# Two-branch block: bidirectional gated linear attention, windowed pooling, gating, final normalisation

A Trainium2 kernel in Tile, and a series of changes to it. Each change is traced through the code, then its result is given.

The kernel normalises and modulates 1024 latent and 256 context tokens, and keeps the transposed activations as hi/lo float32r pairs so that most projection products take three matmuls. For each of four heads it projects q, k and v, applies rotary factors and log-sigmoid gates, builds chunk scores level by level in `A`, and carries forward and backward states between 128-token chunks. Much of the pooling branch and most later projections use seven-product block multiplications, with intermediate results staged in DRAM; a gated output projection, residual and normalisation finish the work. TensorE writes PSUM banks, ScalarE and VectorE drain them, GpSimd does the `pow` steps, and loads and stores are issued on the sync queue. Tile inserts the semaphores, and the slot counts in `BUFS` and `BANKS` decide when a tile of a tag can first be written.

## The inputs

The reference program's inputs, by name, type and shape:

~~~text
x: float32 [1, 1024, 1024]
c: float32 [1, 1024]
ctx: float32 [1, 256, 1024]
c_ctx: float32 [1024]
w_mod: float32 [1, 1024, 3072]
b_mod: float32 [1, 3072]
norm_g: float32 [1, 1024]
w_in: float32 [1, 1024, 7200]
w_gate_up_f: float32 [1, 16, 512]
b_gate_f: float32 [1, 512]
w_gate_up_b: float32 [1, 16, 512]
b_gate_b: float32 [1, 512]
gla_norm_g: float32 [1, 256]
w_pool: float32 [1, 4, 256, 256]
pool_scale: float32 [1, 1024]
w_branch_a: float32 [1, 1024, 1024]
w_branch_b: float32 [1, 1024, 1024]
w_out: float32 [1, 1024, 1024]
final_norm_g: float32 [1024]
~~~

## The kernel

This version passes the check below.

~~~python
from contextlib import ExitStack, nullcontext
import numpy as np
import concourse.bass as bass
import concourse.tile as tile
from concourse import mybir
from concourse._compat import with_exitstack
F32 = mybir.dt.float32
F32R = mybir.dt.float32r
U8 = mybir.dt.uint8
AF = mybir.ActivationFunctionType
ALU = mybir.AluOpType
P = 128
D = 1024
KT = D // P
L = 1024
LC = 256
NH = 4
HALF = 512
CPH = HALF // P
INV_NORM = 1.0 / 16.0
EPS = 1e-6
LEVELS = (64, 32, 16, 8, 4, 2, 1)
WINDOWS = (2, 4, 8, 16)
PAD = 8
O_Q, O_K, O_V, O_ZA, O_LR, O_UB, O_ZB, O_GA, O_GB = 0, 512, 1024, 2048, 3072, 3104, 4128, 5152, 6176
R_C, R_CC, R_BSH, R_BSC, R_NG, R_PS, R_BF, R_BB, R_GG, N_ROWS = 0, 8, 16, 24, 32, 40, 48, 52, 56, 58
C_ID, C_ONE, C_M, C_CNT, N_CONST = 0, 128, 256, 258, 284
BUFS = dict(h=32, wr=2, wh=4, wl=4, z=2, t8=1, lr=5, s2=8, sw=2, v=8, qk=8, bx=1, A=2, kt=2, S=6, S0=4, on=1,
            dec=4, r2=4)
BANKS = dict(pj=3, sc=2, o=1, st=1, tr=1)
@with_exitstack
def hybrid_kernel(ctx: ExitStack, tc: tile.TileContext, x, ctx_in, rows, w_mod, b_gate_row,
                  w_in, w_up_f, w_up_b, w_pool, w_a, w_b, w_out, fin_g, consts, masks, rope, out):
    nc = tc.nc
    sb = ctx.enter_context(tc.tile_pool(name="sb", bufs=1))
    ps = ctx.enter_context(tc.tile_pool(name="ps", bufs=1, space=bass.MemoryType.PSUM))
    dr = ctx.enter_context(tc.tile_pool(name="dr", bufs=1, space=bass.MemoryType.DRAM))
    n_tiles = [0]
    def T(tag, shape, dt=F32):
        n_tiles[0] += 1
        return sb.tile(shape, dt, name=f"{tag}_{n_tiles[0]}", tag=tag, bufs=BUFS[tag])
    def PT(tag):
        n_tiles[0] += 1
        return ps.tile([P, HALF], F32, name=f"p{tag}_{n_tiles[0]}", tag=tag, bufs=BANKS[tag])
    def const(name, shape, dt=F32):
        return sb.tile(shape, dt, name=name)
    def act(out, in_, func=AF.Copy, **kw):
        return nc.scalar.activation(out, in_, func, **kw)
    def tt(out, a, b, op):
        return nc.vector.tensor_tensor(out=out, in0=a, in1=b, op=op)
    def ts(out, a, s1, op0, s2=None, op1=None):
        if op1 is None:
            return nc.vector.tensor_scalar(out=out, in0=a, scalar1=s1, scalar2=None, op0=op0)
        return nc.vector.tensor_scalar(out=out, in0=a, scalar1=s1, scalar2=s2, op0=op0, op1=op1)
    def stt(out, a, s, b, op0, op1):
        return nc.vector.scalar_tensor_tensor(out=out, in0=a, scalar=s, in1=b, op0=op0, op1=op1)
    def mm(out, lhsT, rhs, start, stop):
        return nc.tensor.matmul(out, lhsT=lhsT, rhs=rhs, start=start, stop=stop)
    def load(out, in_):
        return nc.sync.dma_start(out=out, in_=in_)
    def split(hi, lo, src):
        act(hi, src)
        tt(lo, src, hi.bitcast(F32), ALU.subtract)
    def chunks(ap, n=P):
        return ap.rearrange("p (c n) -> p c n", n=n)
    cst = const("cst", [P, N_CONST])
    load(cst, consts)
    ident = cst[:, C_ID:C_ID + P]
    ones = cst[:, C_ONE:C_ONE + P]
    m_lo = cst[:, C_M:C_M + 1]
    m_sgn = cst[:, C_M + 1:C_M + 2]
    rows_sb = T("on", [N_ROWS, P])
    load(rows_sb, rows)
    cols = const("cols", [P, N_ROWS])
    pcol = PT("tr")
    nc.tensor.transpose(pcol[:, :N_ROWS], rows_sb, ident[:N_ROWS, :N_ROWS])
    silc = const("silc", [P, KT, 2])
    act(silc.rearrange("p k s -> p s k"), chunks(pcol[:, R_C:R_C + 16], KT), AF.Silu)
    act(cols, pcol[:, :N_ROWS])
    b1 = const("b1", [P, KT])
    ts(b1, cols[:, R_BSC:R_BSC + KT], 1.0, ALU.add)
    mhalf = const("mhalf", [P, 1])
    nc.vector.memset(mhalf, -0.5)
    msk = const("msk", [P, len(LEVELS), P], U8)
    pow_in = const("pow_in", [P, 10])
    rstd0 = const("rstd0", [P, 10])
    ssq = const("ssq", [P, 10, 2])
    junk = T("A", [P, HALF])
    xs = [None] * 10
    def load_x(t):
        tag = "S0" if t < 2 else "v" if t < 6 else "qk"
        loaded.append(t)
        src = ctx_in[t * P:(t + 1) * P] if t < 2 else x[(t - 2) * P:(t - 1) * P]
        xs[t] = [T(tag, [P, HALF]) for dh in range(2)]
        for dh in range(2):
            load(xs[t][dh], src[:, dh * HALF:(dh + 1) * HALF])
    def normalise(t):
        for dh in range(2):
            act(junk, xs[t][dh], AF.Square, accum_out=ssq[:, t, dh:dh + 1])
        tt(pow_in[:, t:t + 1], ssq[:, t, 0:1], ssq[:, t, 1:2], ALU.add)
        ts(pow_in[:, t:t + 1], pow_in[:, t:t + 1], 1.0 / D, ALU.mult, EPS, ALU.add)
        nc.gpsimd.tensor_tensor(out=rstd0[:, t:t + 1], in0=pow_in[:, t:t + 1], in1=mhalf, op=ALU.pow)
        for dh in range(2):
            ts(xs[t][dh], xs[t][dh], rstd0[:, t:t + 1], ALU.mult)
    def low_rank_weights():
        wraw = T("wr", [P, KT, 32])
        load(wraw, w_in[:, O_LR:O_LR + 32].rearrange("(k p) n -> p k n", p=P))
        wlh, wll = T("wh", [P, KT, 32], F32R), T("wl", [P, KT, 32], F32R)
        split(wlh, wll, wraw)
        wlr = T("z", [P, KT, 2, 2, 2, 16], F32R)
        for d in range(2):
            for part, srcw in enumerate((wlh, wll)):
                for rep in range(2):
                    act(wlr[:, :, d, part, rep, :], srcw[:, :, d * 16:(d + 1) * 16].bitcast(F32))
        wup = T("wr", [P, HALF])
        for rep in range(4):
            load(wup[rep * 16:(rep + 1) * 16], w_up_f)
            load(wup[64 + rep * 16:64 + (rep + 1) * 16], w_up_b)
        wup_hi, wup_lo = T("lr", [P, HALF], F32R), T("lr", [P, HALF], F32R)
        split(wup_hi, wup_lo, wup)
        return wlr, wup_hi, wup_lo
    sA = const("sA", [P, KT, 2])
    shA = const("shA", [P, KT, 2])
    pmt = PT("o")
    sil4 = const("sil4", [P, KT, 4])
    nc.gpsimd.memset(sil4, 0.0)
    act(sil4[:, :, 0:2], silc)
    cs4 = const("cs4", [P, KT, 4], F32R)
    split(cs4[:, :, 0:2], cs4[:, :, 2:4], silc)
    def modulate(kt, t0, n, c, ptag):
        pt = PT(ptag)
        for i in range(n // P):
            nc.tensor.transpose(pt[:, i * P:(i + 1) * P],
                                xs[t0 + i][kt // 4][:, (kt % 4) * P:(kt % 4 + 1) * P], ident)
        return pt[:, :n], sA[:, kt, c:c + 1], shA[:, kt, c:c + 1]
    hH = [[None] * KT for _ in range(2)]
    hL = [[None] * KT for _ in range(2)]
    def split_rows(kt, t0, n, c, hi, lo):
        pt, sc_c, sh_c = modulate(kt, t0, n, c, ("sc", "pj")[kt % 2])
        hf = T("s2", [P, n])
        if kt % 2:
            act(hf, pt, AF.Identity, scale=sc_c, bias=sh_c)
            act(hi, hf)
        else:
            act(hi, pt, AF.Identity, scale=sc_c, bias=sh_c)
            ts(hf, pt, sc_c, ALU.mult, sh_c, ALU.add)
        tt(lo, hf, hi.bitcast(F32), ALU.subtract)
    def latent_rows(g, kts):
        for kt in kts:
            hH[g][kt], hL[g][kt] = T("h", [P, HALF], F32R), T("h", [P, HALF], F32R)
            split_rows(kt, 2 + g * 4, HALF, 0, hH[g][kt], hL[g][kt])
    hcH, hcL = [None] * KT, [None] * KT
    def context_rows():
        for kt in range(KT):
            if kt % 2 == 0:
                hc2, lc2 = T("S", [P, 2, LC], F32R), T("v", [P, 2, LC], F32R)
            hcH[kt], hcL[kt] = hc2[:, kt % 2, :], lc2[:, kt % 2, :]
            split_rows(kt, 0, LC, 1, hcH[kt], hcL[kt])
    token_tiles = [2, 3, 4, 5, 0, 1, 6, 7, 8, 9]
    loaded = []
    for b in range(4):
        s_, half_ = b % 2, b // 2
        c0 = s_ * D + half_ * HALF
        pm = PT("st" if b % 2 else "tr")
        if b == 2:
            wlr, wup_hi, wup_lo = low_rank_weights()
        for kt in range(KT):
            w = T("h", [P, HALF])
            load(w, w_mod[kt * P:(kt + 1) * P, c0:c0 + HALF])
            if kt % 2 == 1 and token_tiles and b * KT + kt in (1, 3, 5, 7, 17, 19, 21, 23, 25, 27):
                load_x(token_tiles.pop(0))
                normalise(loaded[-1])
            if kt % 2 == 0:
                mm(pm[:4], sil4[:, kt, :], w, kt == 0, kt == KT - 1)
                continue
            hi, lo = T("wh", [P, HALF], F32R), T("wl", [P, HALF], F32R)
            split(hi, lo, w)
            mm(pm[:4], cs4[:, kt, :], hi, kt == 0, False)
            mm(pm[:4], cs4[:, kt, :], lo, False, kt == KT - 1)
        mrow = T("on", [4, HALF])
        act(mrow, pm[:4])
        for i in range(4):
            nc.tensor.transpose(pmt[:, b * 16 + i * 4:b * 16 + i * 4 + 4], mrow[:, i * P:(i + 1) * P], ident[:4, :4])
        mv = chunks(pmt[:, b * 16:b * 16 + 16], 4)
        ks = slice(half_ * 4, half_ * 4 + 4)
        col4 = lambda ap: chunks(ap, 1).to_broadcast([P, 4, 2])
        if s_ == 0:
            tt(shA[:, ks, :], mv[:, :, 2:4], col4(cols[:, R_BSH + half_ * 4:R_BSH + half_ * 4 + 4]), ALU.add)
            tt(shA[:, ks, :], shA[:, ks, :], mv[:, :, 0:2], ALU.add)
        else:
            tt(sA[:, ks, :], mv[:, :, 2:4], col4(b1[:, ks]), ALU.add)
            tt(sA[:, ks, :], sA[:, ks, :], mv[:, :, 0:2], ALU.add)
            tt(sA[:, ks, :], sA[:, ks, :], col4(cols[:, R_NG + half_ * 4:R_NG + half_ * 4 + 4]), ALU.mult)
        if b == 1:
            latent_rows(0, range(4))
    for t in token_tiles:
        load_x(t)
    for t in token_tiles:
        normalise(t)
    ahead = [False]
    def wslot(src, shape, col_scale=None):
        _, nk, n = shape
        per = HALF // n
        parts = []
        with tc.high_priority() if ahead[0] else nullcontext():
            raw = T("wr", shape)
            load(raw, src)
            if col_scale is not None:
                tt(raw, raw, col_scale.rearrange("p (k n) -> p k n", k=1).to_broadcast(shape), ALU.mult)
            for k0 in range(0, nk, per):
                kn = min(per, nk - k0)
                hi, lo = T("wh", [P, kn, n], F32R), T("wl", [P, kn, n], F32R)
                split(hi, lo, raw[:, k0:k0 + kn, :])
                parts += [(hi[:, i, :], lo[:, i, :]) for i in range(kn)]
        return parts
    def wcols(w, c0, n=P):
        return w[:, c0:c0 + n].rearrange("(k p) n -> p k n", p=P)
    def wquad(w, c0, col_scale=None):
        parts = []
        for kh in range(2):
            src = w[kh * HALF:(kh + 1) * HALF, c0:c0 + 256]
            parts += wslot(src.rearrange("(k p) n -> p k n", p=P), [P, 4, 256], col_scale)
        return parts
    def proj_t(w, rhs_hi, rhs_lo, n):
        pt = PT("pj")
        nk = len(w)
        for k in range(nk):
            whi, wlo = w[k]
            mm(pt[:, :n], whi, rhs_hi[k], k == 0, False)
            mm(pt[:, :n], whi, rhs_lo[k], False, False)
            mm(pt[:, :n], wlo, rhs_hi[k], False, k == nk - 1)
        return pt
    def proj_n(w, lhs_hi, lhs_lo, tok):
        pt = PT("pj")
        for k in range(KT):
            whi, wlo = w[k]
            mm(pt[:, :256], lhs_hi[k][:, tok], whi, k == 0, False)
            mm(pt[:, :256], lhs_hi[k][:, tok], wlo, False, False)
            mm(pt[:, :256], lhs_lo[k][:, tok], whi, False, k == KT - 1)
        return pt
    R = [None] * 3
    def low_rank(seg, rh, rl):
        n = LC if seg == 0 else HALF
        pt = PT("pj")
        for k in range(KT):
            wl_k = wlr[:, k].rearrange("p d a r n -> p (d a r n)")
            mm(pt[:, :n], wl_k, rh[k], k == 0, False)
            mm(pt[:, :n], wl_k, rl[k], False, k == KT - 1)
        hi_t, t_t = T("sw", [P, HALF], F32R), T("sw", [P, HALF])
        act(hi_t[:, :n], pt[:, :n])
        act(t_t[:, :n], pt[:, :n], scale=m_lo)
        R[seg] = T("lr", [P, HALF], F32R)
        stt(R[seg][:, :n], hi_t[:, :n].bitcast(F32), m_sgn, t_t[:, :n], ALU.mult, ALU.add)
    def gate_in(pt, h, d, seg, n):
        rr = R[seg][64 * d:64 * d + 64, :n]
        for i, w in enumerate((wup_hi, wup_lo)):
            mm(pt, w[64 * d:64 * d + 64, h * P:(h + 1) * P], rr, i == 0, i == 1)
        return cols[:, R_BF + 4 * d + h:R_BF + 4 * d + h + 1]
    def scan(out, src, init):
        nc.vector.tensor_tensor_scan(out=out, data0=ones[:, :out.shape[-1]], data1=src, initial=init,
                                     op0=ALU.mult, op1=ALU.add)
    S0 = [None] * NH
    def ctx_gates():
        e = [T("z", [P, 2, 2, LC]) for _ in range(2)]
        xm = T("bx", [P, 2, 2, 2, LC])
        xm = [xm[:, i] for i in range(2)]
        for h in range(NH):
            pt = PT("o")
            for d in range(2):
                pd = pt[:, d * LC:(d + 1) * LC]
                bcol = gate_in(pd, h, d, 0, LC)
                act(e[h // 2][:, h % 2, d, :], pd, AF.Abs, bias=bcol)
                ts(xm[h // 2][:, h % 2, d, :], pd, bcol, ALU.add, 0.0, ALU.min)
        for t in e:
            act(t, t, AF.Exp, scale=-1.0)
        for t in e:
            act(t, t, AF.Ln, bias=1.0)
        for h in range(NH):
            ls, eh = xm[h // 2][:, h % 2], e[h // 2][:, h % 2]
            tt(ls, ls, eh, ALU.subtract)
            for c in range(2):
                c0, c1 = c * P, (c + 1) * P
                scan(eh[:, 0, c0:c1], ls[:, 0, c0:c1], eh[:, 0, c0 - 1:c0] if c else 0.0)
            scan(eh[:, 1, 1:P], ls[:, 1, 0:P - 1], 0.0)
            scan(eh[:, 1, P:LC], ls[:, 1, P - 1:LC - 1], eh[:, 1, P - 1:P])
        for t in e:
            nc.gpsimd.memset(t[:, :, 1, 0:1], 0.0)
        return [e[h // 2][:, h % 2] for h in range(NH)]
    def transpose_k(src, tag):
        pt = PT("tr")
        for i in range(CPH):
            nc.tensor.transpose(pt[:, i * P:(i + 1) * P], src[i], ident)
        kT = T(tag, [P, CPH, P])
        act(kT, chunks(pt))
        return kT
    def ctx_k(wk):
        kc = T("s2", [P, LC])
        act(kc, proj_t(wk, hcH, hcL, LC)[:, :LC])
        return kc
    def ctx_v(wv):
        vc = T("S", [P, 2, 256])
        for t in range(2):
            act(vc[:, t, :], proj_n(wv, hcH, hcL, slice(t * P, (t + 1) * P))[:, :256])
        return vc
    def weights_k(h):
        return wslot(wcols(w_in, O_K + h * P), [P, KT, P])
    def weights_v(h):
        return wquad(w_in, O_V + h * 256)
    def ctx_state(h, kc, vc):
        bc, xc = e_ctx[h][:, 0, :], e_ctx[h][:, 1, :]
        kk = T("kt", [P, 2, LC])
        tt(kk[:, 0, :], bc[:, LC - 1:LC].to_broadcast([P, LC]), bc, ALU.subtract)
        act(kk[:, 0, :], kk[:, 0, :], AF.Exp, scale=INV_NORM)
        act(kk[:, 1, :], xc, AF.Exp, scale=INV_NORM)
        tt(kk, kk, kc.rearrange("p (d n) -> p d n", d=1).to_broadcast([P, 2, LC]), ALU.mult)
        kT = transpose_k([kk[:, d, t * P:(t + 1) * P] for d in range(2) for t in range(2)], "on")
        pt = PT("st")
        for d in range(2):
            for c in range(2):
                mm(pt[:, d * 256:(d + 1) * 256], kT[:, d * 2 + c, :], vc[:, c, :], c == 0, c == 1)
        S0[h] = T("S0", [P, 2, 256])
        act(S0[h], chunks(pt, 256))
    def rope_apply(pt, hf, scale):
        q = T("qk", [P, HALF])
        act(q, pt, scale=scale)
        sw = T("sw", [P, HALF])
        for a in range(2):
            for b in range(2):
                o = a * 64 + b * 32
                i = a * 64 + (1 - b) * 32
                load(sw[o:o + 32], q[i:i + 32])
        sl = slice(hf * HALF, (hf + 1) * HALF)
        tt(q, q, cosT[:, sl], ALU.mult)
        tt(sw, sw, sinT[:, sl], ALU.mult)
        tt(q, q, sw, ALU.add)
        return q
    def head_v(h, st):
        wv = weights_v(h)
        for t in range(8):
            if t % 2 == 0:
                vt = T("v", [P, 2, 256])
            pt = proj_n(wv, hH[t // CPH], hL[t // CPH], slice((t % CPH) * P, (t % CPH + 1) * P))
            act(vt[:, t % 2, :], pt[:, :256])
            st["v"].append(vt[:, t % 2, :])
        return wv
    def head_k(h, st):
        wk = weights_k(h)
        for hf in range(2):
            st["k"][hf] = rope_apply(proj_t(wk, hH[hf], hL[hf], HALF), hf, 1.0)
        return wk
    def head_q(h, st):
        wq = wslot(wcols(w_in, O_Q + h * P), [P, KT, P])
        for hf in range(2):
            st["q"][hf] = rope_apply(proj_t(wq, hH[hf], hL[hf], HALF), hf, float(P) ** -0.5)
    def new_head():
        return {"q": [None, None], "k": [None, None], "v": []}
    DEC_OFF = {2: 0, 4: 256, 8: 384, 16: 448, 32: 480, 64: 496, 128: 504}
    N_DEC = 508
    def outer(t, n):
        return t.rearrange("p (g f n) -> p g f n", f=4, n=n)[:, :, 0:4:3, :]
    def inner(t, n):
        return t.rearrange("p (g f n) -> p g f n", f=4, n=n)[:, :, 1:3, :]
    def level(t, hl):
        t = t.rearrange("p n d -> p (n d)").rearrange("p (g x) -> p g x", x=4 * hl)[:, :, 1:4 * hl - 1]
        return t.rearrange("p g (s r) -> p g s r", s=2)[:, :, :, 0:2 * hl - 1:2]
    def gates(h):
        both = T("bx", [P, 2, 2, HALF])
        e, one = [both[:, hf] for hf in range(2)], [None, None]
        for hf in (1, 0):
            one[hf] = [T("s2", [P, HALF]) for _ in range(2)]
            for d in range(2):
                pt = PT(('o', 'tr', 'sc', 'sc')[2 * hf + d])
                bcol = gate_in(pt, h, d, hf + 1, HALF)
                for t in range(2):
                    a = 0 if d != t else 1
                    src = chunks(pt, 2)[:, :, t:t + 1]
                    act(chunks(e[hf][:, a, :], 2)[:, :, t:t + 1], src, AF.Abs, bias=bcol)
                    ts(chunks(one[hf][a], 2)[:, :, t:t + 1], src, bcol, ALU.add, 0.0, ALU.min)
        act(both, both, AF.Exp, scale=-1.0)
        act(both, both, AF.Ln, bias=1.0)
        for hf in (1, 0):
            for a in range(2):
                tt(one[hf][a], one[hf][a], e[hf][:, a, :], ALU.subtract)
            src = one[hf]
            for hl in (2, 4, 8, 16, 32, 64, 128):
                n = HALF // hl
                dst = [e[hf][:, a, DEC_OFF[hl]:DEC_OFF[hl] + n] for a in range(2)]
                for a in range(2):
                    tt(dst[a].rearrange("p (g f n) -> p g f n", f=2, n=1), outer(src[a], 1), inner(src[1 - a], 1),
                       ALU.add)
                src = dst
        for hf in (1, 0):
            for a in range(2):
                act(one[hf][a], one[hf][a], AF.Exp, scale=INV_NORM)
        act(both[:, :, :, :N_DEC], both[:, :, :, :N_DEC], AF.Exp, scale=INV_NORM)
        return one, e
    def level_scores(hl, A, q, k):
        pl = PT("sc")
        n = P // (2 * hl)
        for c in range(CPH):
            mm(pl[:, c * P:(c + 1) * P], k[:, c * P:(c + 1) * P], level(q, hl)[:, c * n:(c + 1) * n], True, True)
        li = LEVELS.index(hl)
        nc.vector.copy_predicated(A, msk[:, li:li + 1, :].to_broadcast([P, CPH, P]), chunks(pl))
    def double_q(hl, t, dec):
        t = level(t, hl)
        dec = dec.rearrange("p (g s n) -> p g s n", s=2, n=1)[:, :, ::-1, :]
        tt(t, t, dec.to_broadcast([P, HALF // (2 * hl), 2, hl]), ALU.mult)
    def double_k(hl, cur, rest, dec):
        shape = [P, HALF // (4 * hl), 2, hl]
        new = T("s2", [P, HALF])
        (nc.vector.tensor_copy if hl < 1 else act)(inner(new, hl), inner(rest, hl))
        tt(outer(new, hl), outer(cur, hl), inner(dec, 1).to_broadcast(shape), ALU.mult)
        tt(inner(rest, hl), inner(cur, hl), outer(dec, 1).to_broadcast(shape), ALU.mult)
        return new
    def head_scores(h, st, decays):
        one, e = decays
        res = [None, None]
        for hf in (1, 0):
            q, k = st["q"][hf], st["k"][hf]
            A = T("A", [P, CPH, P])
            pd = PT("sc")
            for c in range(CPH):
                cs = slice(c * P, (c + 1) * P)
                mm(pd[:, cs], k[:, cs], q[:, cs], True, True)
            stt(A, chunks(pd), 2.0, ident.rearrange("p (c n) -> p c n", c=1).to_broadcast([P, CPH, P]),
                ALU.mult, ALU.mult)
            qd = T("z", [P, L + 2 * PAD])[:, :L].rearrange("p (n d) -> p n d", d=2)
            q2 = q.rearrange("p (g s n) -> p g s n", s=2, n=1)
            tt(level(qd, 1), q2, one[hf][0].rearrange("p (g s n) -> p g s n", s=2, n=1), ALU.mult)
            tt(qd.rearrange("p (g s) d -> p g (s d)", s=2)[:, :, 0:4:3], chunks(q, 2), chunks(one[hf][1], 2), ALU.mult)
            ck = k
            dec = one[hf]
            for hl in LEVELS[::-1]:
                level_scores(hl, A, qd, ck)
                ck = double_k(hl, ck, k, dec[0])
                double_q(hl, qd, dec[1])
                dec = [e[hf][:, a, DEC_OFF[2 * hl]:DEC_OFF[2 * hl] + HALF // (2 * hl)] for a in range(2)]
            dc = T("dec", [P, 2, CPH])
            act(dc, e[hf][:, :, DEC_OFF[P]:N_DEC])
            by_chunk = []
            for c in range(CPH):
                cs, o = slice(c * P, (c + 1) * P), c % 2
                by_chunk.append((qd[:, cs, 0], qd[:, cs, 1], (ck, k)[o][:, cs], (k, ck)[o][:, cs],
                                 dc[:, 1 - o, c:c + 1], dc[:, o, c:c + 1]))
            res[hf] = A, list(zip(*by_chunk))
        return res
    def gla(h, st, decays):
        v = st["v"]
        ST = [T("S", [P, 2, 256]) for _ in range(6)]
        slots = [t[:, i, :] for t in ST for i in range(2)]
        Sb = slots[:7] + [S0[h][:, 1, :]]
        Sf = [S0[h][:, 0, :]] + slots[7:11] + slots[:3]
        scores = head_scores(h, st, decays)
        for hf in (1, 0):
            _, (_, _, _, kb, _, db) = scores[hf]
            kT = transpose_k(kb, "kt")
            for c in range(CPH - 1, -1, -1):
                ch = hf * CPH + c
                if ch == 0:
                    continue
                if c % 2 == 1:
                    pt = chunks(PT("st"), 256)
                mm(pt[:, c % 2, :], kT[:, c, :], v[ch], True, True)
                stt(Sb[ch - 1], Sb[ch], db[c], pt[:, c % 2, :], ALU.mult, ALU.add)
        for hf in range(2):
            A, (qf, qb, kf, _, df, _) = scores[hf]
            kT = transpose_k(kf, "kt")
            for c in range(CPH):
                ch = hf * CPH + c
                if ch == 7:
                    continue
                if c % 2 == 0:
                    pt = chunks(PT("st"), 256)
                mm(pt[:, c % 2, :], kT[:, c, :], v[ch], True, True)
                stt(Sf[ch + 1], Sf[ch], df[c], pt[:, c % 2, :], ALU.mult, ALU.add)
            for cp in range(2):
                po = chunks(PT(('o', 'sc', 'tr', 'o')[2 * hf + cp]), 256)
                on = T(('sw', 'sw', 'A', 'on')[2 * hf + cp], [P, 2, 256])
                r2 = T("r2", [P, 3, 2])
                for j in range(2):
                    c = cp * 2 + j
                    ch = hf * CPH + c
                    mm(po[:, j, :], A[:, c, :], v[ch], True, False)
                    mm(po[:, j, :], qf[c], Sf[ch], False, False)
                    mm(po[:, j, :], qb[c], Sb[ch], False, True)
                    act(on[:, j, :], po[:, j, :], AF.Square, accum_out=r2[:, 0, j:j + 1])
                ts(r2[:, 1, :], r2[:, 0, :], 1.0 / 256, ALU.mult, EPS, ALU.add)
                nc.gpsimd.tensor_tensor(out=r2[:, 2, :], in0=r2[:, 1, :], in1=mhalf.to_broadcast([P, 2]), op=ALU.pow)
                for j in range(2):
                    act(on[:, j, :], po[:, j, :], scale=r2[:, 2, j:j + 1])
                c0 = hf * CPH + cp * 2
                load(o_dram[h][c0:c0 + 2].rearrange("c p n -> p c n"), on)
    msk_f = T("bx", [P, len(LEVELS), P])
    load(msk_f, masks)
    nc.vector.tensor_copy(msk, msk_f)
    rope_t = T("t8", [P, 2, L])
    load(rope_t, rope)
    cosT, sinT = rope_t[:, 0, :], rope_t[:, 1, :]
    latent_rows(0, range(4, KT))
    low_rank(1, hH[0], hL[0])
    context_rows()
    low_rank(0, hcH, hcL)
    latent_rows(1, range(0, KT))
    low_rank(2, hH[1], hL[1])
    e_ctx = ctx_gates()
    st = new_head()
    wk = head_k(0, st)
    kc = ctx_k(wk)
    head_q(0, st)
    decays = gates(0)
    wv = head_v(0, st)
    ctx_state(0, kc, ctx_v(wv))
    ahead[0] = True
    for h in range(1, NH):
        ctx_state(h, ctx_k(weights_k(h)), ctx_v(weights_v(h)))
    o_dram = [dr.tile([KT, P, 256], F32, name=f"o{h}") for h in range(NH)]
    ga_dram = [dr.tile([P, L], F32, name=f"ga{i}") for i in range(2 * NH)]
    for h in range(NH):
        gla(h, st, decays)
        if h + 1 < NH:
            st = new_head()
            decays = gates(h + 1)
            head_k(h + 1, st)
            head_q(h + 1, st)
            head_v(h + 1, st)
    def pool_gate(g):
        zb = [[None, None], [None, None]]
        for m in range(2):
            wz = wslot(wcols(w_in, O_ZB + g * 256 + m * P), [P, KT, P])
            for hf in range(2):
                zb[m][hf] = T("qk", [P, HALF])
                act(zb[m][hf], proj_t(wz, hH[hf], hL[hf], HALF), AF.Silu)
        return zb
    OPS = ("R11", "T2", "T3", "T1", "R21", "T4", "R22")
    gb_dram = [{n: dr.tile([P, HALF], F32, name=f"gb{g}_{n}") for n in OPS} for g in range(4)]
    cnt0 = [C_CNT + sum(WINDOWS[:g]) - g for g in range(4)]
    def pool_pad():
        u = T("t8", [P, 2, L + 2 * PAD])
        nc.gpsimd.memset(u[:, :, :PAD], 0.0)
        nc.gpsimd.memset(u[:, :, PAD + L:], 0.0)
        return u
    def pool_u(g):
        u = pool_pad()
        for m in range(2):
            wu = wslot(wcols(w_in, O_UB + g * 256 + m * P), [P, KT, P])
            for hf in range(2):
                act(u[:, m, PAD + hf * HALF:PAD + (hf + 1) * HALF], proj_t(wu, hH[hf], hL[hf], HALF))
        return u
    def pool_diff(g, u):
        w = WINDOWS[g]
        half = w // 2
        s = [T("z", [P, L + 2 * PAD]) for _ in range(2)]
        a, b = 1, PAD + L + 7
        tt(s[0][:, a:b], u[:, a - 1:b - 1], u[:, a:b], ALU.add)
        cur, step = 0, 1
        while step * 2 < w:
            a, b = a + step, b - step
            tt(s[1 - cur][:, a:b], s[cur][:, a - step:b - step], s[cur][:, a + step:b + step], ALU.add)
            cur, step = 1 - cur, step * 2
        sv = s[cur][:, PAD:PAD + L]
        for c0, n, t0 in ((cnt0[g], half, 0), (cnt0[g] + half, half - 1, L - half + 1)):
            if n:
                tt(sv[:, t0:t0 + n], sv[:, t0:t0 + n], cst[:, c0:c0 + n], ALU.mult)
        stt(sv, sv, 1.0 / w, u[:, PAD:PAD + L], ALU.mult, ALU.subtract)
        res = []
        for hf in range(2):
            res.append((T("s2", [P, HALF], F32R), T("s2", [P, HALF], F32R)))
            split(*res[hf], sv[:, hf * HALF:(hf + 1) * HALF])
        return res
    def block_values(g, r11, r12, r22, r21):
        dst = gb_dram[g]
        load(dst["R11"], r11)
        load(dst["R22"], r22)
        load(dst["R21"], r21)
        tt(r11, r12, r11, ALU.subtract)
        load(dst["T1"], r11)
        tt(r12, r22, r12, ALU.subtract)
        load(dst["T3"], r12)
        tt(r22, r22, r11, ALU.subtract)
        load(dst["T2"], r22)
        tt(r21, r21, r22, ALU.subtract)
        load(dst["T4"], r21)
    def pool_mix(g, d, zb):
        wp = wslot(w_pool[g].rearrange("(k p) n -> p k n", p=P), [P, 2, 256])
        for m in range(2):
            kt = 2 * g + m
            wpm = [tuple(t[:, m * P:(m + 1) * P] for t in pair) for pair in wp]
            for hf in range(2):
                pt = proj_t(wpm, [d[i][hf][0] for i in range(2)], [d[i][hf][1] for i in range(2)], HALF)
                z_ = zb[m][hf]
                stt(z_, pt, cols[:, R_PS + kt:R_PS + kt + 1], z_, ALU.mult, ALU.mult)
        block_values(g, zb[0][0], zb[0][1], zb[1][1], zb[1][0])
    half_tile = {}
    def slot2(tag, dt=F32R):
        if tag in ("t8", "bx"):
            if (tag, dt) in half_tile:
                row = half_tile.pop((tag, dt))[:, 1, :]
            else:
                half_tile[tag, dt] = T(tag, [P, 2, L + (2 * PAD if tag == "t8" else 0)], dt)
                row = half_tile[tag, dt][:, 0, :]
            return row[:, :HALF], row[:, HALF:L]
        if tag == "z":
            big = T("z", [P, L + 2 * PAD], dt)
            return big[:, :HALF], big[:, HALF:L]
        return T(tag, [P, HALF], dt), T(tag, [P, HALF], dt)
    def half(ap, hf):
        return ap[:, hf * HALF:(hf + 1) * HALF]
    def f(t):
        return t.bitcast(F32)
    def block_operands(o, val):
        def put(n, v):
            if n not in o:
                o[n] = slot2(tags[n])
                split(*o[n], v)
        r11, r12, r22, r21, tags = val
        put("R11", r11)
        tt(r11, r12, r11, ALU.subtract)
        tt(r12, r22, r12, ALU.subtract)
        put("R22", r22)
        tt(r22, r22, r11, ALU.subtract)
        put("R21", r21)
        tt(r21, r21, r22, ALU.subtract)
        for n, v in (("T2", r22), ("T3", r12), ("T1", r11), ("T4", r21)):
            put(n, v)
        return o
    def operands_h(g, tags, temps):
        k0, k1 = 2 * g, 2 * g + 1
        o = {"R11": (hH[0][k0], hL[0][k0]), "R21": (hH[0][k1], hL[0][k1]), "R22": (hH[1][k1], hL[1][k1])}
        val = [T(t, [P, HALF]) for t in temps]
        for v, (hf, kt) in zip(val, ((0, k0), (1, k0), (1, k1), (0, k1))):
            tt(v, f(hH[hf][kt]), f(hL[hf][kt]), ALU.add)
        return block_operands(o, val + [tags])
    def operands_dram(src, tags):
        o = {}
        for n in OPS:
            raw = T("qk", [P, HALF])
            load(raw, src[n])
            o[n] = slot2(tags[n])
            split(*o[n], raw)
        return o
    n_pieces = [0]
    piece_tag = ["h"]
    def block_weights(w, c0):
        raw = [T("wr", [P, 4, 256]) for _ in range(2)]
        for j in range(2):
            load(raw[j], w[:, c0:c0 + 256].rearrange("(g j p) n -> j p g n", j=2, p=P)[j])
        (l11, l21), (l12, l22) = [(r[:, :, :P], r[:, :, P:]) for r in raw]
        def piece():
            n_pieces[0] += 1
            th, tl = (("wh", "wl"), ("wh", "wl"), (piece_tag[0],) * 2)[n_pieces[0] % 3]
            return T(th, [P, 4, P], F32R), T(tl, [P, 4, P], F32R)
        res = {}
        def put(n, v):
            res[n] = piece()
            split(*res[n], v)
        put("L11", l11)
        s1 = T("on", [P, 4, P])
        tt(s1, l21, l22, ALU.add)
        tt(l21, l11, l21, ALU.subtract)
        tt(l11, s1, l11, ALU.subtract)
        put("S2", l11)
        put("S3", l21)
        put("S1", s1)
        put("L12", l12)
        tt(l12, l12, l11, ALU.subtract)
        put("L22", l22)
        put("S4", l12)
        return res
    PRODUCTS = (("L11", "R11"), ("S2", "T2"), ("S3", "T3"), ("S1", "T1"), ("L12", "R21"), ("L22", "T4"), ("S4", "R22"))
    BANK_CYCLE = ("pj", "sc", "pj", "sc", "pj")
    n_banks = [0]
    def block_product(w, c0, ops, outs, post, by_rows=False, pre=None):
        with tc.high_priority():
            wt = block_weights(w, c0)
        if pre:
            pre()
        (o11, o12), (o21, o22) = outs
        def part(pt, i, g):
            (a_hi, a_lo), (x_hi, x_lo) = wt[PRODUCTS[i][0]], ops[g][PRODUCTS[i][1]]
            mm(pt, a_hi[:, g, :], x_hi, g == 0, False)
            mm(pt, a_hi[:, g, :], x_lo, False, False)
            mm(pt, a_lo[:, g, :], x_hi, False, g == 3)
        def take(pt, i):
            if i == 0:
                act(o11, pt)
            elif i == 1:
                tt(o12, o11, pt, ALU.add)
            elif i == 2:
                tt(o21, o12, pt, ALU.add)
            elif i == 3:
                tt(o22, o21, pt, ALU.add)
                tt(o12, o12, pt, ALU.add)
                post(1, 1)
            elif i == 4:
                tt(o11, o11, pt, ALU.add)
                post(0, 0)
            elif i == 5:
                tt(o21, o21, pt, ALU.add)
                post(1, 0)
            else:
                tt(o12, o12, pt, ALU.add)
                post(0, 1)
        if by_rows:
            banks = [PT(t) for t in ("pj", "pj", "pj", "sc", "sc", "o", "st")]
            for g in range(4):
                for i in range(7):
                    part(banks[i], i, g)
            for i in range(7):
                take(banks[i], i)
            return
        for i in range(7):
            n_banks[0] += 1
            pt = PT(BANK_CYCLE[n_banks[0] % 5])
            for g in range(4):
                part(pt, i, g)
            take(pt, i)
    h_tags = {"T2": ["v"] * 4, "T3": ["lr", "lr", "S0", "S0"], "T1": ["S", "S", "S", "A"], "T4": ["bx", "bx", "kt", "sw"]}
    h_ops = []
    order = (1,0,2,3)
    def pool_gate_blocks(g, by_rows=False):
        outs = [[T("qk", [P, HALF]) for _ in range(2)] for _ in range(2)]
        block_product(w_in, O_ZB + g * 256, h_ops, outs,
                      lambda m, hf: act(outs[m][hf], outs[m][hf], AF.Silu), by_rows)
        return outs
    def pool_u_blocks(g, by_rows=False):
        u = pool_pad()
        outs = [[u[:, m, PAD + hf * HALF:PAD + (hf + 1) * HALF] for hf in range(2)] for m in range(2)]
        block_product(w_in, O_UB + g * 256, h_ops, outs, lambda m, hf: None, by_rows)
        return u
    def add_h_ops():
        k = len(h_ops)
        h_ops.append(operands_h(k, {n: t[k] for n, t in h_tags.items()},
                                ("A", "A", "sw", "sw") if k < 3 else ("wh", "wh", "wl", "wl")))
    def out_tiles(tag="s2"):
        return [[T(tag, [P, HALF]) for _ in range(2)] for _ in range(2)]
    sg_dram = [[dr.tile([P, L], F32, name=f"sg{i}_{m}") for m in range(KT)] for i in range(2)]
    def gate_pair(i, mp, tag="s2"):
        outs = out_tiles(tag)
        def post(m, hf):
            act(outs[m][hf], outs[m][hf], AF.Sigmoid)
            load(half(sg_dram[i][2 * mp + m], hf), outs[m][hf])
        block_product(w_in, (O_GB, O_GA)[i] + mp * 256, h_ops, outs, post)
    zb, d, u, h = {}, {}, {}, range(4)
    u[0] = pool_u(order[0])
    zb[0] = pool_gate(order[0])
    d[0] = [pool_diff(order[0], u[0][:, m, :]) for m in range(2)]
    u[1] = pool_u(order[1])
    for _ in range(4):
        add_h_ops()
    pool_mix(order[0], d[0], zb[0])
    d[1] = [pool_diff(order[1], u[1][:, m, :]) for m in range(2)]
    u[2] = pool_u_blocks(order[2])
    zb[1] = pool_gate_blocks(order[1])
    pool_mix(order[1], d[1], zb[1])
    zb[2] = pool_gate_blocks(order[2])
    d[2] = [pool_diff(order[2], u[2][:, m, :]) for m in range(2)]
    pool_mix(order[2], d[2], zb[2])
    u[3] = pool_u_blocks(order[3])
    zb[3] = pool_gate_blocks(order[3])
    d[3] = [pool_diff(order[3], u[3][:, m, :]) for m in range(2)]
    gate_pair(0, 0, "h")
    pool_mix(order[3], d[3], zb[3])
    piece_tag[0] = "qk"
    def release_order(tags):
        return [tags[n][g] for n in OPS for g in range(4)]
    def op_tags(lists):
        return {n: [lists[g][i] for g in range(4)] for i, n in enumerate(OPS)}
    freed = release_order(dict(h_tags, R11=["h"] * 4, R21=["h"] * 4, R22=["h"] * 4))
    b_tags = op_tags([["h"] * 4 + ["t8"] * 2 + ["z"], freed[:7], freed[7:14], freed[14:21]])
    spare = freed[21:]
    mb_dram = [dr.tile([P, L], F32, name=f"mb{m}") for m in range(KT)]
    gate = T("z", [P, L + 2 * PAD])[:, :D]
    nc.gpsimd.memset(gate, 0.0)
    load(gate[0:1, :], b_gate_row)
    def gb_operands(g):
        return operands_dram(gb_dram[g], {n: b_tags[n][g] for n in OPS})
    def gated_heads(h):
        outs, o_in = out_tiles(), {}
        def pre():
            for m, hf in ((1, 1), (0, 0), (1, 0), (0, 1)):
                o_in[m, hf] = T("qk", [P, CPH, P])
                load(o_in[m, hf], o_dram[h][hf * CPH:(hf + 1) * CPH, :, m * P:(m + 1) * P].rearrange("c p n -> p c n"))
        def post(m, hf):
            act(outs[m][hf], outs[m][hf], AF.Silu)
            pt = PT(('tr', 'o', 'st', 'sc')[2 * m + hf])
            for c in range(CPH):
                nc.tensor.transpose(pt[:, c * P:(c + 1) * P], o_in[m, hf][:, c, :], ident)
            stt(outs[m][hf], pt, cols[:, R_GG + m:R_GG + m + 1], outs[m][hf], ALU.mult, ALU.mult)
            load(half(ga_dram[2 * h + m], hf), outs[m][hf])
        block_product(w_in, O_ZA + h * 256, h_ops, outs, post, False, pre)
    gb_ops = []
    for h in range(NH):
        gated_heads(h)
    for i in range(2):
        for mp in range(4):
            if (i, mp) != (0, 0):
                gate_pair(i, mp)
            if (i, mp) == (1, 1):
                gb_ops.append(gb_operands(0))
    gb_ops += [gb_operands(g) for g in range(1, 4)]
    def pool_out(mp):
        outs, sg = out_tiles(), {}
        def pre():
            for m, hf in ((1, 1), (0, 0), (1, 0), (0, 1)):
                sg[m, hf] = T("qk", [P, HALF])
                load(sg[m, hf], half(sg_dram[0][2 * mp + m], hf))
        def post(m, hf):
            tt(outs[m][hf], outs[m][hf], sg[m, hf], ALU.mult)
            load(half(mb_dram[2 * mp + m], hf), outs[m][hf])
        block_product(w_b, mp * 256, gb_ops, outs, post, mp == 0, pre)
    for mp in range(4):
        pool_out(mp)
    freed = release_order(b_tags)
    ga_tags, rest = spare + freed[:9], freed[9:]
    mb_tags, rest = rest[:2], rest[2:]
    gaH = [[None] * KT for _ in range(2)]
    gaL = [[None] * KT for _ in range(2)]
    for kt in range(KT):
        for hf in range(2):
            pair = slot2(ga_tags[2 * kt + hf])
            raw = T("qk", [P, HALF])
            load(raw, half(ga_dram[kt], hf))
            split(*pair, raw)
            gaH[hf][kt], gaL[hf][kt] = pair
    merged = []
    for m in range(KT):
        o = [T("s2", [P, HALF]) for _ in range(2)] if m < 4 else slot2(rest.pop(0), F32)
        wy = wslot(wcols(w_a, m * P), [P, KT, P])
        mb = slot2(mb_tags[m % 2], F32)
        for hf in range(2):
            sg = T("qk", [P, HALF])
            load(sg, half(sg_dram[1][m], hf))
            load(mb[hf], half(mb_dram[m], hf))
            tt(o[hf], sg, proj_t(wy, gaH[hf], gaL[hf], HALF), ALU.mult)
            tt(o[hf], o[hf], mb[hf], ALU.add)
        merged.append(o)
        if m < 4:
            for kt in (2 * m, 2 * m + 1):
                for hf in range(2):
                    wgt = T("qk", [P, HALF])
                    load(wgt, half(w_mod[kt * P:(kt + 1) * P, 2 * D:], hf))
                    stt(half(gate, hf), wgt, silc[:, kt, 0:1], half(gate, hf), ALU.mult, ALU.add)
        elif m == 4:
            for hf in range(2):
                pt = PT("tr")
                mm(pt, ones, half(gate, hf), True, True)
                act(half(gate, hf), pt)
    mH = [[None] * KT for _ in range(2)]
    mL = [[None] * KT for _ in range(2)]
    for m in range(KT):
        for hf in range(2):
            mH[hf][m], mL[hf][m] = slot2(ga_tags[2 * m + hf])
            split(mH[hf][m], mL[hf][m], merged[m][hf])
    rest += mb_tags
    y = [slot2(rest.pop(0), F32) for t in range(KT)]
    for t in range(KT):
        for dh in range(2):
            load(y[t][dh], x[t * P:(t + 1) * P, dh * HALF:(dh + 1) * HALF])
    fg = T("z", [P, L + 2 * PAD])[:, :D]
    load(fg, fin_g.partition_broadcast(P))
    yss = const("yss", [P, KT, 4])
    yst = const("yst", [P, KT, 3])
    def finish(t, yv, fgv):
        ts(yst[:, t, 1:2], yss[:, t, 3:4], 1.0 / D, ALU.mult, yst[:, t, 0:1], ALU.add)
        nc.gpsimd.tensor_tensor(out=yst[:, t, 2:3], in0=yst[:, t, 1:2], in1=mhalf, op=ALU.pow)
        tt(yv, yv, fgv, ALU.mult)
        for dh in range(2):
            if dh:
                act(y[t][dh], y[t][dh], scale=yst[:, t, 2:3])
            else:
                ts(y[t][dh], y[t][dh], yst[:, t, 2:3], ALU.mult)
            load(out[t * P:(t + 1) * P, dh * HALF:(dh + 1) * HALF], y[t][dh])
    for c in range(4):
        cs = slice(c * 256, (c + 1) * 256)
        wo = wquad(w_out, c * 256, gate[:, cs])
        for t in range(KT):
            hf = t // CPH
            pt = proj_n(wo, mH[hf], mL[hf], slice((t % CPH) * P, (t % CPH + 1) * P))
            yv = y[t][c // 2][:, (c % 2) * 256:(c % 2 + 1) * 256]
            tt(yv, yv, pt[:, :256], ALU.add)
            sq = T("s2", [P, 256])
            act(sq, yv, AF.Square, accum_out=yss[:, t, c:c + 1])
            if c < 3:
                tt(yv, yv, fg[:, cs], ALU.mult)
            if c == 2:
                nc.vector.tensor_reduce(out=yst[:, t, 0:1], in_=yss[:, t, :3], op=ALU.add, axis=mybir.AxisListType.X)
                ts(yst[:, t, 0:1], yst[:, t, 0:1], 1.0 / D, ALU.mult, EPS, ALU.add)
            if c == 3:
                finish(t, yv, fg[:, cs])
def shape_constants():
    cst = np.zeros((P, N_CONST), np.float32)
    cst[:, C_ID:C_ID + P] = np.eye(P)
    cst[:, C_ONE:C_ONE + P] = 1.0
    lo_row = (np.arange(P) // 16) % 2
    cst[:, C_M] = lo_row
    cst[:, C_M + 1] = 1 - 2 * lo_row
    c0 = C_CNT
    for w in WINDOWS:
        h = w // 2
        cst[:, c0:c0 + h] = w / (np.arange(h) + h)
        t = np.arange(L - h + 1, L)
        cst[:, c0 + h:c0 + w - 1] = w / (L - t + h)
        c0 += w - 1
    i = np.arange(P)
    masks = np.zeros((P, len(LEVELS), P), np.float32)
    for n, h in enumerate(LEVELS):
        same = (i[:, None] // (2 * h)) == (i[None, :] // (2 * h))
        other = (i[:, None] // h) != (i[None, :] // h)
        masks[:, n, :] = same & other
    nf = 32
    freqs = (np.float32(10000.0) ** (-np.arange(nf, dtype=np.float32) / nf)).astype(np.float32)
    t = np.arange(L)
    row, col = (t // 64).astype(np.float32), (t % 64).astype(np.float32)
    rope = np.zeros((P, 2, L), np.float32)
    for a, pos in enumerate((row, col)):
        ang = (pos[None, :] * freqs[:, None]).astype(np.float32)
        for b in range(2):
            sl = slice(a * 64 + b * 32, a * 64 + b * 32 + 32)
            rope[sl, 0] = np.cos(ang)
            rope[sl, 1] = np.sin(ang) * (1 if b else -1)
    return cst, masks, rope
def kernel(**inputs):
    import concourse.bacc as bacc
    from concourse.bass_utils import run_bass_kernel_spmd
    def get(name):
        return np.ascontiguousarray(inputs[name])
    b_mod = get("b_mod")[0]
    rows = np.concatenate([
        get("c").reshape(8, P), get("c_ctx").reshape(8, P), b_mod[:2 * D].reshape(16, P),
        get("norm_g").reshape(8, P), get("pool_scale").reshape(8, P), get("b_gate_f").reshape(4, P),
        get("b_gate_b").reshape(4, P), get("gla_norm_g").reshape(2, P)], axis=0)
    cst, masks, rope = shape_constants()
    arrays = {
        "x": get("x")[0], "ctx": get("ctx")[0], "rows": rows, "w_mod": get("w_mod")[0],
        "b_gate_row": np.ascontiguousarray(b_mod[2 * D:]).reshape(1, D), "w_in": get("w_in")[0],
        "w_up_f": get("w_gate_up_f")[0], "w_up_b": get("w_gate_up_b")[0], "w_pool": get("w_pool")[0],
        "w_a": get("w_branch_a")[0], "w_b": get("w_branch_b")[0], "w_out": get("w_out")[0],
        "fin_g": get("final_norm_g"), "consts": cst, "masks": masks, "rope": rope,
    }
    nc = bacc.Bacc("TRN2", target_bir_lowering=False, num_devices=1)
    args = [nc.dram_tensor(n, a.shape, mybir.dt.from_np(a.dtype), kind="ExternalInput").ap()
            for n, a in arrays.items()]
    args.append(nc.dram_tensor("out", (L, D), F32, kind="ExternalOutput").ap())
    with tile.TileContext(nc) as tc:
        hybrid_kernel(tc, *args)
    r = run_bass_kernel_spmd(nc, [arrays], core_ids=[0])
    return r.results[0]["out"].reshape(1, L, D)
~~~

## The check

Each version is built for the chip and then run in the instruction-level simulator with its race detector on. The run must end, and the outputs must be finite and agree with the reference within bounds. A version can fail by a data race (a PSUM bank conflict among them), a semaphore race, a deadlock, NaN or inf, wrong values, a read of memory that it has not written, or a refusal by the build. The simulator fills memory that was never written with NaN and refuses most reads of bytes that still belong to an earlier tile. Tile gives a tile its slot at its first write; tiles of one tag take their slots in the order in which the code first writes them, while other ready work may be reordered; a deadlock over slots is found when the kernel is built.

## Change 1, to the kernel above

~~~diff
--- before.py
+++ after.py
@@ -88,7 +88,7 @@
     junk = T("A", [P, HALF])
     xs = [None] * 10
     def load_x(t):
-        tag = "S0" if t < 2 else "v" if t < 6 else "qk"
+        tag = "S0" if t < 2 else "v" if t < 6 else ("kt", "S", "s2", "s2")[t - 6]
         loaded.append(t)
         src = ctx_in[t * P:(t + 1) * P] if t < 2 else x[(t - 2) * P:(t - 1) * P]
         xs[t] = [T(tag, [P, HALF]) for dh in range(2)]
@@ -156,21 +156,18 @@
                 hc2, lc2 = T("S", [P, 2, LC], F32R), T("v", [P, 2, LC], F32R)
             hcH[kt], hcL[kt] = hc2[:, kt % 2, :], lc2[:, kt % 2, :]
             split_rows(kt, 0, LC, 1, hcH[kt], hcL[kt])
-    token_tiles = [2, 3, 4, 5, 0, 1, 6, 7, 8, 9]
     loaded = []
     for b in range(4):
         s_, half_ = b % 2, b // 2
         c0 = s_ * D + half_ * HALF
         pm = PT("st" if b % 2 else "tr")
-        if b == 2:
-            wlr, wup_hi, wup_lo = low_rank_weights()
         for kt in range(KT):
             w = T("h", [P, HALF])
             load(w, w_mod[kt * P:(kt + 1) * P, c0:c0 + HALF])
-            if kt % 2 == 1 and token_tiles and b * KT + kt in (1, 3, 5, 7, 17, 19, 21, 23, 25, 27):
-                load_x(token_tiles.pop(0))
+            if half_ == 0 and kt % 4 == 3:
+                load_x(2 + 2 * b + kt // 4)
                 normalise(loaded[-1])
-            if kt % 2 == 0:
+            if kt % (4 - 2 * half_) != 3 - 2 * half_:
                 mm(pm[:4], sil4[:, kt, :], w, kt == 0, kt == KT - 1)
                 continue
             hi, lo = T("wh", [P, HALF], F32R), T("wl", [P, HALF], F32R)
@@ -191,12 +188,8 @@
             tt(sA[:, ks, :], mv[:, :, 2:4], col4(b1[:, ks]), ALU.add)
             tt(sA[:, ks, :], sA[:, ks, :], mv[:, :, 0:2], ALU.add)
             tt(sA[:, ks, :], sA[:, ks, :], col4(cols[:, R_NG + half_ * 4:R_NG + half_ * 4 + 4]), ALU.mult)
-        if b == 1:
-            latent_rows(0, range(4))
-    for t in token_tiles:
-        load_x(t)
-    for t in token_tiles:
-        normalise(t)
+            if half_ == 0:
+                latent_rows(0, range(4))
     ahead = [False]
     def wslot(src, shape, col_scale=None):
         _, nk, n = shape
@@ -304,6 +297,8 @@
         return vc
     def weights_k(h):
         return wslot(wcols(w_in, O_K + h * P), [P, KT, P])
+    def weights_q(h):
+        return wslot(wcols(w_in, O_Q + h * P), [P, KT, P])
     def weights_v(h):
         return wquad(w_in, O_V + h * 256)
     def ctx_state(h, kc, vc):
@@ -490,23 +485,36 @@
                     act(on[:, j, :], po[:, j, :], scale=r2[:, 2, j:j + 1])
                 c0 = hf * CPH + cp * 2
                 load(o_dram[h][c0:c0 + 2].rearrange("c p n -> p c n"), on)
-    msk_f = T("bx", [P, len(LEVELS), P])
-    load(msk_f, masks)
-    nc.vector.tensor_copy(msk, msk_f)
+    wlr, wup_hi, wup_lo = low_rank_weights()
+    st = new_head()
+    wk, wq = weights_k(0), weights_q(0)
+    for t in (6, 7, 8, 9):
+        load_x(t)
     rope_t = T("t8", [P, 2, L])
     load(rope_t, rope)
     cosT, sinT = rope_t[:, 0, :], rope_t[:, 1, :]
+    for t in (0, 1):
+        load_x(t)
+    msk_f = T("bx", [P, len(LEVELS), P])
+    load(msk_f, masks)
+    def half_head(hf):
+        st["k"][hf] = rope_apply(proj_t(wk, hH[hf], hL[hf], HALF), hf, 1.0)
+        st["q"][hf] = rope_apply(proj_t(wq, hH[hf], hL[hf], HALF), hf, float(P) ** -0.5)
     latent_rows(0, range(4, KT))
+    half_head(0)
+    for t in (6, 7, 8, 9):
+        normalise(t)
     low_rank(1, hH[0], hL[0])
+    latent_rows(1, range(0, KT))
+    half_head(1)
+    low_rank(2, hH[1], hL[1])
+    for t in (0, 1):
+        normalise(t)
     context_rows()
     low_rank(0, hcH, hcL)
-    latent_rows(1, range(0, KT))
-    low_rank(2, hH[1], hL[1])
+    kc = ctx_k(wk)
     e_ctx = ctx_gates()
-    st = new_head()
-    wk = head_k(0, st)
-    kc = ctx_k(wk)
-    head_q(0, st)
+    nc.vector.tensor_copy(msk, msk_f)
     decays = gates(0)
     wv = head_v(0, st)
     ctx_state(0, kc, ctx_v(wv))
~~~

The change gives token tiles 6 to 9 the tags kt, S and s2, alters which w_mod tiles are split, moves low_rank_weights later, and projects head 0's k and q per half before the context rows. Two things are to be checked: whether msk_f's bx slot can be released before xm in ctx_gates takes it, and whether the raw token tiles leave enough kt, S and s2 slots.

`BUFS` gives `bx` one slot. `msk_f` takes it at `load(msk_f, masks)` and has one reader, `nc.vector.tensor_copy(msk, msk_f)`, now printed after `ctx_gates()`, where `xm` is the next `bx` tile. The copy needs only that load and `msk`, a constant with its own slot. Nothing from `ctx_gates` feeds it, so it is ready work that may run while `xm` waits, and the slot comes free.

`xs[6]` fills both `kt` slots, `xs[7]` takes two of six `S` slots, and `xs[8]` and `xs[9]` take four of eight `s2` slots. Their last readers are the transposes of `latent_rows(1, range(0, KT))`. Each `split_rows` holds one `hf`, so the four other `s2` slots rotate. `context_rows` needs four `S` tiles, and 2 + 4 = 6. The next `kt` tile is `kk` in `ctx_state`, which comes later.

`half_head(0)` fills two of three `pj` banks, and `act(q, pt, scale=scale)` drains them into `qk`, where no raw token sits: both halves ask for four of eight slots. So `latent_rows(1)` gets its banks and frees every raw tile.

Verdict: it passes the check.

Result: the version passed the check.

## Change 2, on top of change 1

~~~diff
--- before.py
+++ after.py
@@ -88,7 +88,7 @@
     junk = T("A", [P, HALF])
     xs = [None] * 10
     def load_x(t):
-        tag = "S0" if t < 2 else "v" if t < 6 else ("kt", "S", "s2", "s2")[t - 6]
+        tag = "S0" if t < 2 else "v" if t < 6 else "qk"
         loaded.append(t)
         src = ctx_in[t * P:(t + 1) * P] if t < 2 else x[(t - 2) * P:(t - 1) * P]
         xs[t] = [T(tag, [P, HALF]) for dh in range(2)]
@@ -344,7 +344,7 @@
             st["k"][hf] = rope_apply(proj_t(wk, hH[hf], hL[hf], HALF), hf, 1.0)
         return wk
     def head_q(h, st):
-        wq = wslot(wcols(w_in, O_Q + h * P), [P, KT, P])
+        wq = weights_q(h)
         for hf in range(2):
             st["q"][hf] = rope_apply(proj_t(wq, hH[hf], hL[hf], HALF), hf, float(P) ** -0.5)
     def new_head():
~~~

The change loads token tiles 6 to 9 into qk slots again and makes head_q call weights_q. Two things are to be checked: whether rope_apply in half_head(0) can get qk slots while xs[6] to xs[9] await latent_rows(1), and whether the pj banks and sw slots that half_head(0) and low_rank(1) take in code order leave latent_rows(1) able to run.

`qk` has eight slots, and `load_x` for tokens 6 to 9 makes two tiles each, so all eight are held. `xs[t][0]` is last read by the transposes of `latent_rows(1)` at `kt` 0 to 3, `xs[t][1]` by those at 4 to 7. `half_head(0)` comes first in the code: its two `proj_t` results wait in `pj` banks for `act(q, pt, scale=scale)`, whose `q` needs a ninth `qk` slot. The call to `weights_q(h)` builds the same `wslot` and changes nothing.

`pj` has three banks, and the third goes to `low_rank(1)`. Its drain writes `hi_t`, an `sw` tile that follows the two `sw` tiles of `rope_apply` in code order; those are first filled from the unwritten `q`. The third bank therefore stays full.

In `latent_rows(1)`, `kt` 0 passes through `sc`, but `kt` 1 asks for `pj` and finds none. `kt` 2 and 4 fill both `sc` banks and cannot drain, because their `h` and `s2` tiles come after those of `kt` 1; `kt` 6 waits too. No raw tile sees its last transpose, so `qk` waits on `pj` and `pj` on `qk`: a deadlock.

Verdict: it deadlocks.

Result: the version deadlocked.

~~~text
DeadlockException: Deadlock detected!
Tile t8_782_4448 (needed by I-4449, InstMemset from kernel.py::547) is waiting for a slot of tag 't8' of pool 'sb' (bufs=1); all of that tag's slots are held by t8_118_437.
Tile qk_141_518 (needed by I-519, InstActivation from kernel.py::48) is waiting for a slot of tag 'qk' of pool 'sb' (bufs=8); all of that tag's slots are held by qk_110_421, qk_111_422, qk_112_425, qk_113_426, qk_114_429, qk_115_430, qk_116_433, qk_117_434.
Tile wr_268_1365 (needed by I-1366, InstDMACopy from kernel.py::60) is waiting for a slot of tag 'wr' of pool 'sb' (bufs=2); all of that tag's slots are held by wr_238_1061, wr_243_1071.
[cut]
~~~

## Change 3, to the kernel above

~~~diff
--- before.py
+++ after.py
@@ -396,9 +396,13 @@
         return one, e
     def level_scores(hl, A, q, k):
         pl = PT("sc")
-        n = P // (2 * hl)
+        n, hc = P // (2 * hl), P // 2
         for c in range(CPH):
-            mm(pl[:, c * P:(c + 1) * P], k[:, c * P:(c + 1) * P], level(q, hl)[:, c * n:(c + 1) * n], True, True)
+            for r in range(2):
+                cols_, k0 = (c * P + (1 - r if hl == hc else r) * hc), c * P + r * hc
+                ql = level(q, hl)
+                ql = ql[:, c:c + 1, 1 - r, :] if hl == hc else ql[:, c * n + r * n // 2:c * n + (r + 1) * n // 2]
+                mm(pl[r * hc:(r + 1) * hc, cols_:cols_ + hc], k[:, k0:k0 + hc], ql, True, True)
         li = LEVELS.index(hl)
         nc.vector.copy_predicated(A, msk[:, li:li + 1, :].to_broadcast([P, CPH, P]), chunks(pl))
     def double_q(hl, t, dec):
~~~

The change replaces each chunk's full matmul in level_scores with two matmuls, each covering 64 keys and 64 queries, and keeps the copy_predicated as it was. Two things are to be checked: whether every element of pl that copy_predicated reads through chunks(pl) has been written, and whether ql and cols_ pair each half of k with the queries that msk selects at every level.

Each `mm` now writes `pl[r * hc:(r + 1) * hc, cols_:cols_ + hc]`, a 64-by-64 block. Four chunks times two blocks give 32768 of the 65536 elements in `pl`. `head_scores` walks `LEVELS[::-1]`, so `hl` is 1 first: rows 0–63 receive columns 0–63 of each chunk, rows 64–127 receive columns 64–127, and the other two quarters receive nothing.

`sc` has two banks. `gates(0)` filled both over 128 partitions and 512 columns, for `hf` 1 with `d` 0 and 1. The next two `sc` tiles are `pd`, which is written whole, and this first `pl`. `copy_predicated` reads all of `chunks(pl)`, so half of its input is bytes that still belong to the gate tile for `d` 1. The simulator refuses that read.

The pairing is right: below `hl` 64, `ql` takes `n // 2` groups, the 64 queries from `c * P + r * hc`; at 64 it takes side `1 - r`, matching `cols_`. `msk` is zero over the unwritten quarters, so the copy would leave `A` unchanged there; the fault is the read itself.

Verdict: it reads memory that it has not written, or goes out of bounds.

Result: the version read memory that it had not written, or went out of bounds.

~~~text
RuntimeError: Attempt to read data for psum tensor psc_360_1800 (id: 75) accessed memory that's potentially conflicting with
  - psc_241_1019 (line 44, id: 44)
~~~

## Change 4, to the kernel above

~~~diff
--- before.py
+++ after.py
@@ -61,6 +61,11 @@
     def split(hi, lo, src):
         act(hi, src)
         tt(lo, src, hi.bitcast(F32), ALU.subtract)
+    def split_loaded(hi, lo, src):
+        raw = lo.bitcast(F32)
+        load(raw, src)
+        act(hi, raw)
+        tt(lo, raw, hi.bitcast(F32), ALU.subtract)
     def chunks(ap, n=P):
         return ap.rearrange("p (c n) -> p c n", n=n)
     cst = const("cst", [P, N_CONST])
@@ -633,10 +638,8 @@
     def operands_dram(src, tags):
         o = {}
         for n in OPS:
-            raw = T("qk", [P, HALF])
-            load(raw, src[n])
             o[n] = slot2(tags[n])
-            split(*o[n], raw)
+            split_loaded(*o[n], src[n])
         return o
     n_pieces = [0]
     piece_tag = ["h"]
@@ -818,9 +821,7 @@
     for kt in range(KT):
         for hf in range(2):
             pair = slot2(ga_tags[2 * kt + hf])
-            raw = T("qk", [P, HALF])
-            load(raw, half(ga_dram[kt], hf))
-            split(*pair, raw)
+            split_loaded(*pair, half(ga_dram[kt], hf))
             gaH[hf][kt], gaL[hf][kt] = pair
     merged = []
     for m in range(KT):
~~~

The change loads the DRAM operands in operands_dram and the gaH/gaL loop straight into the lo tile, viewed as F32, and splits there, without a qk staging tile. Two things are to be checked: whether lo may be filled by load and overwritten in place while remaining a valid F32R matmul operand, and whether loads that take b_tags and ga_tags slots directly can always obtain them.

`raw` is `lo.bitcast(F32)`, so `load` copies F32 to F32. The Trainium skill (DMA page) allows a cast only from GpSimd and counts any float32r destination as one; this destination is F32, so the sync queue may issue it. `act(hi, raw)` reads `raw`, then `tt(lo, raw, hi.bitcast(F32), ALU.subtract)` reads both and writes `lo` as F32R. Tile orders the three through the same tiles. Input and output coincide element for element, and the skill's VectorE page gives `tensor_tensor` no two-port mode, so no element is overwritten before it is read. The values that the matmuls read from `lo` are those of an F32R write, as in `split`.

`gb_operands(0)` takes eight `h` tiles, the `t8` tile and one `z`. The eight even `kt` tiles of `hH[1]` and `hL[1]` appear in no `h_ops` entry, `t8` served `u[3]`, and `gate` holds only one of two `z` slots. Groups 1 to 3 and `spare` follow `release_order`, freed by `gate_pair(1, 3)`; `freed[:9]` is freed by `pool_out(3)`. Neither product needs a tile that waits on it, and `qk` only loses claimants, so each load gets its slot.

Verdict: it passes the check.

Result: the version passed the check.
